# A change to a kernel

A Trainium2 kernel in raw Bass. Each change is traced through the code before it is run; then its result is given, and at the end why.

## The inputs

From the reference program:

~~~python
D_MODEL = 2048
BATCH = 1
SEQ = 256
DEPTH = 1
HEAD_DIM = 64
N_HEADS_SWA = 16
N_KV_SWA = 2
N_HEADS_FOX = 16
WINDOW = 128
BLOCK = 128
D_FF = 5632
CONV_WIDTH = 3
EPS = 1e-6
D_SWA = N_HEADS_SWA * HEAD_DIM
D_KV_SWA = N_KV_SWA * HEAD_DIM
D_FOX = N_HEADS_FOX * HEAD_DIM
D_MIX = D_SWA + D_FOX
D_IN = D_SWA + 2 * D_KV_SWA + 3 * D_FOX + N_HEADS_FOX
CTX_LEN = 256
GRID_W = 64
N_Q_HEADS = D_MODEL // (2 * HEAD_DIM)
N_KV_HEADS = N_Q_HEADS // 4
ATTN_WIDTH = N_Q_HEADS * HEAD_DIM
KV_WIDTH = N_KV_HEADS * HEAD_DIM
POOL_WINDOWS = (2, 4, 8, 16)
POOL_GROUPS = len(POOL_WINDOWS)
POOL_WIDTH = D_MODEL - ATTN_WIDTH
POOL_GROUP_DIM = POOL_WIDTH // POOL_GROUPS
MIX_WIDTH = ATTN_WIDTH + POOL_WIDTH
IN_WIDTH = ATTN_WIDTH + 2 * KV_WIDTH + POOL_WIDTH
D_FF_2 = 4 * D_MODEL
ROPE_BASE = 10000.0
N_MOD = 6
NEG_INF = -1e30
_drawn_inputs = setup_inputs
def setup_inputs(seed=0):
    out = dict(first_inputs(seed))
    for name, value in second_inputs(seed + 1).items():
        if name != "x":
            out[name + "_2"] = value
    return out
def setup_inputs(seed=0):
    import zlib
    import numpy as np
    out = dict(_drawn_inputs(seed))
    spreads = {}
    factors = {'conv_b': 3.515,
     'ctx_2': 6.005,
     'norm_attn_w_2': 8.0,
     'norm_mlp_w_2': 8.0,
     'b_ada_2': 2.928,
     'attn_sink_2': 8.0,
     'pool_scale_2': 4.858,
     'final_norm_w_2': 2.91}
    for name, (base, spread) in spreads.items():
        noise = np.random.default_rng([zlib.crc32(name.encode()), seed]).standard_normal(out[name].shape)
        drawn = base * np.exp(spread * noise) if base else spread * noise
        out[name] = __import__('jax').numpy.asarray(drawn.astype(out[name].dtype))
    for name, factor in factors.items():
        out[name] = (out[name] * factor).astype(out[name].dtype)
    return out
~~~

## The kernel

This version passes the check below. Parts that the changes do not touch are left out, as marked.

~~~python
from contextlib import ExitStack
import numpy as np
import concourse.bass as bass
from concourse import mybir
F32 = mybir.dt.float32
F32R = mybir.dt.float32r
ALU = mybir.AluOpType
ACT = mybir.ActivationFunctionType
AX_X = mybir.AxisListType.X
P = 128
TOK = 256
NB = TOK // P
D = 2048
KT = D // P
# ... lines 15 to 17 left out
N = 512
CK = N // P
LOADK = 4
STEPK = 2
# ... lines 22 to 25 left out
GV = N // 2
CT1 = FF1 // P
CTS = 2 * CT1
UPS1 = (8, 8, 6)
W_IN2 = 2560
Q2, K2, V2, U2 = 0, 1024, 1280, 1536
KV2 = 4
FF2 = 8192
GROUPS2 = 4
WINDOWS = (2, 4, 8, 16)
PG = 256
# ... lines 37 to 42 stand in the diff
NEG = -1e30
C_ID, C_QS, C_TRI, C_ONE, C_ALI, C_CAU, C_MASK, C_COS, C_SIN, C_END = 0, 128, 136, 264, 392, 776, 1160, 2184, 2312, 2440
SLOPES = 2.0 ** (-8.0 * np.arange(1, HEADS + 1) / HEADS)
PV = DH + 1
BIG = 3e38
PHASES = [("in1", 9, 4), ("out1", 4, 4), ("up1a", 8, 4), ("down1a", 4, 4), ("up1b", 8, 4), ("down1b", 4, 4),
          ("up1c", 6, 4), ("down1c", 4, 3), ("in2", 5, 4), ("out2", 4, 4), ("mlp2", 32, 4)]
FIRST_LOAD, FIRST_EVAC = {}, {}
# ... lines 51 to 58 left out
def constants():
# ... lines 60 to 72 left out
    for b in range(NB):
        q = b * P + p
        t[:, C_MASK + b * N:C_MASK + b * N + TOK] = np.where(np.abs(q - c) <= 128, 0.0, NEG)
        for rc, pos in enumerate((q // 64, q % 64)):
            ang = (pos.astype(np.float32) * freq[None, :]).astype(np.float32)
            for half in range(2):
                at = b * DH + rc * 32 + half * 16
                t[:, C_COS + at:C_COS + at + 16] = np.cos(ang)
                t[:, C_SIN + at:C_SIN + at + 16] = np.sin(ang) * (-1.0 if half == 0 else 1.0)
# ... lines 82 to 87 left out
def build(nc, a):
# ... lines 89 to 120 left out
    h_hi = place("h_hi", [P, KT, TOK], "h", dt=F32R)
    h_lo = place("h_lo", [P, KT, TOK], "h", 16 * KB_, F32R)
    a_hi = place("a_hi", [P, KT, TOK], "act", dt=F32R)
    a_lo = place("a_lo", [P, KT, TOK], "act", 16 * KB_, F32R)
# ... lines 125 to 168 left out
    ident, qscale = consts[:, 0:P], consts[:, P:P + 8]
# ... lines 170 to 172 left out
    premix = small("premix", [P, KT])
    convw = small("convw", [P, 4, CTS])
    bada = small("bada", [P, 96])
    adac = small("adac", [P, 8, KT])
    silu = small("silu", [P, 2, KT])
    comb = small("comb", [P, KT])
    combc = small("combc", [P, KT])
    ones_col = small("ones_col", [P, 1])
    ones_again = small("ones_again", [P, 1])
# ... lines 182 to 203 left out
    G = ctx.enter_context(nc.psum_tensor("G", [P, 4, N], F32))
    T = ctx.enter_context(nc.psum_tensor("T", [P, 4, N], F32))
    def sem(name):
        return ctx.enter_context(nc.semaphore(name))
    x_in = [sem(f"x_in{g}") for g in range(4)]
    pre_in, pre_turned, pre_ready, pre_hi = sem("pre_in"), sem("pre_turned"), sem("pre_ready"), sem("pre_hi")
    table_in, vec_in, vec2_in, misc_in = sem("table_in"), sem("vec_in"), sem("vec2_in"), sem("misc_in")
    raw_full = [sem(f"raw_full{i}") for i in range(8)]
    hi_ready, lo_ready, step_done = sem("hi_ready"), sem("lo_ready"), sem("step_done")
    bank_evac = sem("bank_evac")
    turned, up_read = sem("turned"), sem("up_read")
    base_ready, tap1, gelu_done, conv_used, a_first, a_ready = (
        sem("base_ready"), sem("tap1"), sem("gelu_done"), sem("conv_used"), sem("a_first"), sem("a_ready"))
    vec_turned, vec2_turned, cols_ready, cols2_ready, silu_e = (
        sem("vec_turned"), sem("vec2_turned"), sem("cols_ready"), sem("cols2_ready"), sem("silu_e"))
# ... lines 219 to 224 stand in the diff
    x_new, crossed, block_done = sem("x_new"), sem("crossed"), sem("block_done")
    vchain = sem("vchain")
    row_full, x_again, ctx_in, tab1_in, tab2_in, pool_in, final_in = (
        sem("row_full"), sem("x_again"), sem("ctx_in"), sem("tab1_in"), sem("tab2_in"), sem("pool_in"), sem("final_in"))
    y_zero, v_ones, va_ready, vb_ready, v2_ready = (
        sem("y_zero"), sem("v_ones"), sem("va_ready"), sem("vb_ready"), sem("v2_ready"))
    z_ready, e_ready, e1_ready, l_ready, lf_ready, c_done, c_ready = (
        sem("z_ready"), sem("e_ready"), sem("e1_ready"), sem("l_ready"), sem("lf_ready"), sem("c_done"), sem("c_ready"))
    qk_turned, qk_act, qk_dve = sem("qk_turned"), sem("qk_act"), sem("qk_dve")
    s_ready, es_in, masked, es_ready, p_ready, pt_turned, pt_act, pt_dve, pt_used, o_evac = (
        sem("s_ready"), sem("es_in"), sem("masked"), sem("es_ready"), sem("p_ready"), sem("pt_turned"),
        sem("pt_act"), sem("pt_dve"), sem("pt_used"), sem("o_evac"))
    dup_ready, rope_done, pooled_mm, pooled_ev = (
        sem("dup_ready"), sem("rope_done"), sem("pooled_mm"), sem("pooled_ev"))
    g_turned, g_copied, g_stored = sem("g_turned"), sem("g_copied"), sem("g_stored")
    out_ready, out_act, out_stored = sem("out_ready"), sem("out_act"), sem("out_stored")
    row_summed, row_added = sem("row_summed"), sem("row_added")
# ... lines 242 to 260 left out
    def bank(q):
        return T[:, q % 4, :]
# ... lines 263 to 268 left out
    def accs(q):
        if q == ADA_RUNS[ADA_LAST][0]:
            return [ada_acc5[:]]
        return [ada_third[:] if i == 2 else ada_acc[:, i] for i in ADA_ORDER[q][1]]
# ... lines 273 to 275 left out
    NARROW = 7
    def qk1(t, n=1):
        return qk1a[:, t:t + n, :] if t < 12 else qk1b[:, t - 12:t - 12 + n, :]
    def tt(pair):
        return T[:, 2 * pair:2 * pair + 2, :].rearrange("p a (j n) -> p (a j) n", n=TOK)
    block = ctx.enter_context(nc.Block())
    @block.sync
    def _(sp):
        def x_piece(g):
            sp.dma_start(x[:, :, g * N:g * N + N], tokens(a["x"])[:, :, g * N:g * N + N]).then_inc(x_in[g], 16)
        def load(l, src, d=0):
            for half in range(2):
                s = 2 * l + half
                if s >= 8:
                    sp.wait_ge(lo_ready, s - 7 + 2 * d)
                for k in range(2):
                    if len(src.shape) == 4:
                        dst, part = raw[:, s % 8, :, GV * k:GV * k + GV], src[:, STEPK * half:STEPK * half + STEPK, k, :]
                    else:
                        dst, part = raw[:, s % 8, k, 0:src.shape[2]], src[:, STEPK * half + k, :]
                    sp.dma_start(dst, part).then_inc(raw_full[s % 8], 16)
        def chunk(l, w, col, d=0, width=N, t0=0, loads=4):
            for k in range(loads):
                load(l + k, w[:, bass.ds(t0 + LOADK * k, LOADK), bass.ds(col, width)], d)
# ... lines 300 to 330 left out
        for k, col in enumerate((0, N, K2, U2, U2 + N)):
            chunk(l0 + 4 * k, w_in2, col)
# ... lines 333 to 336 left out
        with sp.Fori(0, GROUPS2) as g:
            for c in range(4):
                chunk(l0 + 4 * c, w_up2, g * (4 * N) + c * N, g * 32)
            for c in range(4):
                for k in range(4):
                    load(l0 + 16 + 4 * c + k,
                         w_down2[:, bass.ds(g * KT + LOADK * k, LOADK), c * N:c * N + N], g * 32)
        for b in range(NB):
            for half in range(2):
                cols = slice(half * 1024, half * 1024 + 1024)
                sp.wait_ge(out_ready, 2 * b + half + 1)
                sp.wait_ge(out_act, 2 * b + half + 1)
# ... lines 349 to 351 left out
    def _(pool):
# ... lines 353 to 369 left out
        def ada(run):
            q, first, count = ADA_RUNS[run]
            part, n = ADA_ORDER[q][0], ADA_BASE[run]
            def tile(t, half, wait):
                if wait is not None:
                    pool.wait_ge(ada_used, wait)
                pool.dma_start(ada_tiles(run)[:, half, :],
                               w_ada[:, bass.ds(t + first // 2, 1), part * D + half * ADA_HALF:part * D + (half + 1) * ADA_HALF]
                               .rearrange("p a n -> p (a n)")).then_inc(ada_full[half], 16)
# ... lines 379 to 399 left out
        pool.wait_ge(o_evac, 16)
        pool.wait_ge(squared, SQUARED["out1b"])
        load_row(a["post_mix_g"])
        pool.wait_ge(prep_turned, PREP["out1"] + UNITS)
        pool.dma_start(x[:], tokens(a["x"])).then_inc(x_again, 16)
        ada(2)
        ada(3)
        pool.wait_ge(x_new, X_NEW["up1"] + UNITS)
# ... lines 408 to 417 stand in the diff
        pool.wait_ge(h_ready, PREP["ctx"] + UNITS)
        pool.dma_start(tab2[:], a["table"][:, C_MASK:C_END]).then_inc(tab2_in, 16)
        pool.wait_ge(bank_evac, FIRST_EVAC["in2"] + 6)
        pool.memset(vx2[:], 1.0).then_inc(v_ones, 1)
        pool.wait_ge(bank_evac, FIRST_EVAC["out2"])
        pool.dma_start(pool_a[:], a["pool_table"].rearrange("p b (g t) -> p b g t", g=4)).then_inc(pool_in, 16)
        pool.dma_start(pool_w[:], a["pool_w_2"][0].rearrange("g (c p) d -> p g c d", p=P)).then_inc(pool_in, 16)
        pool.wait_ge(g_stored, 16)
# ... lines 426 to 436 left out
    def _(act):
        act.dma_start(consts[:], a["table"][:, C_ID:C_TRI]).then_inc(table_in, 16)
        act.dma_start(stage[0:KT, 6, :], a["pre_mix_g"][0].rearrange("(t p) -> t p", p=P)).then_inc(pre_in, 16)
# ... lines 440 to 451 left out
        def sqrt_table():
            act.activation(unused[:], ones_col[:], ACT.Sqrt)
# ... lines 454 to 458 left out
        def high(name, q, gain, hi, k0=0):
            act.wait_ge(prep_turned, PREP[name] + q + 1)
            if gain is None:
                ins = act.activation(pair_of(hi, q), bank(q), ACT.Copy)
            else:
                for j in range(2):
                    k = 2 * q + j
                    ins = act.activation(hi[:, k, :], bank(q)[:, TOK * j:TOK * j + TOK], ACT.Copy,
                                         scale=gain[:, k - k0:k - k0 + 1])
# ... lines 468 to 479 left out
        def hi(s, d=0, width=N):
# ... lines 481 to 483 left out
            act.activation(w_hi[:, s % 4, :, 0:width], raw[:, s % 8, :, 0:width],
# ... lines 485 to 489 left out
        def body(s, d=0, post=None, n=8):
            his(s + 3, 3, d)
            if post:
                post[0]()
            his(s + 6, 1, d)
            if post:
                post[1]()
            his(s + 7, n - 4, d)
        def evac(dst, parity, func=ACT.Copy, width=N, s=None, d=0, scaled=False):
            act.wait_ge(step_done, s + d)
            for b in range(NB):
                scale = rstdx[:, b:b + 1] if scaled else 1.0
                act.activation(dst(b), G[:, 2 * parity + b, 0:width], func, scale=scale).then_inc(bank_evac, 1)
        act.wait_ge(table_in, 16)
        act.activation(unused[:], ident[:, 0:1], ACT.Exp)
        act.wait_ge(pre_ready, 1)
        s0 = 2 * FIRST_LOAD["in1"]
# ... lines 507 to 534 left out
        s0 = 2 * FIRST_LOAD["in1"]
        def in1_evac(n):
            width = W_IN1 - 8 * N if n == NARROW else N
# ... lines 538 to 595 left out
        for j in range(HEADS):
# ... lines 597 to 599 left out
            act.activation(pt1[:, 2 * j % 4, :], T[:, 0, 0:3 * P], ACT.Copy).then_inc(pt_act, 1)
# ... lines 601 to 608 left out
        s0 = 2 * FIRST_LOAD["out1"]
# ... lines 610 to 673 left out
        def post1(u, tile, du=0, dt=0):
            def taps():
                act.wait_ge(turned, u + 1 + du)
                if u >= 1:
                    act.wait_ge(conv_used, u + du)
# ... lines 679 to 683 left out
            def gelu():
                act.wait_ge(up_read, u + 1 + du)
# ... lines 686 to 727 left out
        for g, n in zip("abc", UPS1):
            s0, u0 = 2 * FIRST_LOAD["up1" + g], UP0["up1" + g]
# ... lines 730 to 746 left out
            s0, per = 2 * FIRST_LOAD["down1" + g], 8 if n == 8 else 6
# ... lines 748 to 769 left out
        s0 = 2 * FIRST_LOAD["in2"]
# ... lines 771 to 777 left out
        for k, col in enumerate((0, N, K2, U2, U2 + N)):
# ... lines 779 to 812 left out
        for j in range(HEADS):
            for i in range(2):
# ... lines 815 to 818 left out
                act.activation(pt2[:, u % 4, :], T[:, i, :], ACT.Copy).then_inc(pt_act, 1)
            if j + 2 < HEADS:
                exps2(j + 2)
        for g in range(4):
            act.wait_ge(pooled_mm, g + 1)
            act.activation(pooled[:, 2 * g:2 * g + 2, :], G[:, g, :].rearrange("p (a n) -> p a n", a=2),
                           ACT.Copy).then_inc(pooled_ev, 1)
        s0 = 2 * FIRST_LOAD["out2"]
# ... lines 827 to 831 left out
        for c in range(4):
            if c == 0:
                his(s0 + 7, 4)
            else:
                if c == 3:
                    sqrt_table()
                body(s0 + 8 * c, n=7 if c == 3 else 8)
# ... lines 839 to 843 left out
        begin(2 * FIRST_LOAD["mlp2"], lambda q: high_shifted("up2", q, comb, adac[:, 3, :], h_hi))
        s0, u0 = 2 * FIRST_LOAD["mlp2"], UP0["mlp2"]
        def post2(u, du):
            def square():
                act.wait_ge(turned, u + 1 + du)
                act.wait_ge(a_ready, u + du)
                act.activation(conv[:], tt(0), ACT.Square).then_inc(up_read, 1)
            return square, lambda: None
        def group2(s, u, d, du, begun=False, last=False):
            for c in range(4):
                if c == 0 and begun:
                    his(s + 8, 3)
                else:
                    body(s + 8 * c, d, post2(u + c - 1, du) if c else None)
                up_evac(c, s + 8 * c + 8, d, ACT.Relu)
            for c in range(4):
                body(s + 32 + 8 * c, d, None if c else post2(u + 3, du))
                if last and c:
                    new_squares("final")(c - 1)
        group2(s0, u0, 0, 0, begun=True)
        with act.Fori(0, GROUPS2 - 2) as g:
            group2(s0 + 64, u0 + 4, g * 64, g * 4)
        group2(s0 + 64 * (GROUPS2 - 1), u0 + 4 * (GROUPS2 - 1), 0, 0, last=True)
# ... lines 867 to 876 left out
    def _(dve):
        chain = [0]
        def link(ins):
            chain[0] += 1
            ins.then_inc(vchain, 1)
            dve.wait_ge(vchain, chain[0])
        def lo(s, d=0, width=N):
# ... lines 884 to 886 left out
            dve.tensor_tensor(w_lo[:, s % 4, :, 0:width], raw[:, s % 8, :, 0:width],
                              w_hi[:, s % 4, :, 0:width].bitcast(F32), ALU.subtract).then_inc(lo_ready, 1)
# ... lines 889 to 891 left out
        def ada_op(run, k, d=0, dt=0):
            q, first, _ = ADA_RUNS[run]
            half, n = k % 2, ADA_BASE[run] + k
            dve.wait_ge(ada_full[half], 16 * (n // 2 + 1) + dt * 16)
            if n:
                dve.wait_ge(ada_used, n + d)
            for c, acc in enumerate(accs(q)):
                if first + k < 2 and run != ADA_LAST:
                    ins = dve.tensor_scalar(acc[:, half, :], ada_w[:, half, :], silu[:, c, 0:1], None, ALU.mult)
                else:
                    ins = dve.scalar_tensor_tensor(out=acc[:, half, :], in0=ada_tiles(run)[:, half, :],
                                                   scalar=silu[:, c, bass.ds(dt + (first + k) // 2, 1)],
                                                   in1=acc[:, half, :], op0=ALU.mult, op1=ALU.add)
            ins.then_inc(ada_used, 1)
        def first_finish(c):
            dve.wait_ge(ada_summed, c + 1)
            src = G[:, 3, 0:KT] if c else T[:, 3, 0:KT]
            dve.tensor_tensor(adac[:, 6 * c, :], src, bada[:, 0:KT], ALU.add).then_inc(first_read, 1)
            if c:
# ... lines 911 to 924 stand in the diff
            raw_sums = ssq[:, cols] if keep is None else keep
            link(dve.tensor_reduce(raw_sums, sums[:, :, parts], AX_X, ALU.add))
            dve.tensor_scalar(ssq[:, cols], raw_sums, 1.0 / width, EPS, ALU.mult, ALU.add).then_inc(mean_ready, 1)
            if meanwhile is not None:
                meanwhile()
            dve.wait_ge(root_ready, k + 1)
            dve.reciprocal(dst, ssq[:, 4 + at:4 + at + NB]).then_inc(rstd_ready, 1)
            dve.wait_ge(rstd_ready, k + 1)
# ... lines 933 to 939 left out
        def low(name, q, gain, hi, lo_out, k0=0):
            dve.wait_ge(prep_hi, PREP[name] + q + 1)
            if gain is None:
                ins = dve.tensor_tensor(pair_of(lo_out, q), bank(q), pair_of(hi, q).bitcast(F32), ALU.subtract)
            else:
                for j in range(2):
                    k = 2 * q + j
                    ins = dve.scalar_tensor_tensor(out=lo_out[:, k, :], in0=bank(q)[:, TOK * j:TOK * j + TOK],
                                                   scalar=gain[:, k - k0:k - k0 + 1], in1=hi[:, k, :].bitcast(F32),
# ... lines 949 to 953 left out
        dve.memset(ones_col[:], 1.0)
        dve.wait_ge(pre_turned, 1)
        dve.tensor_copy(premix[:], G[:, 3, 0:KT]).then_inc(pre_ready, 1)
        dve.wait_ge(pre_ready, 1)
        s0 = 2 * FIRST_LOAD["in1"]
        def first_low(q):
            low("in1", q, premix, h_hi, h_lo)
        def silu_columns():
# ... lines 962 to 964 left out
            link(dve.tensor_scalar(flat, flat, 1.0, None, ALU.add))
            link(dve.reciprocal(flat, flat))
            link(dve.tensor_tensor(flat, flat, gains[:, 0:32], ALU.mult))
        def in1_tile(k):
            half = k % 2
            dve.wait_ge(ada_full[half], 16 * (k // 2 + 1))
            for c in range(2):
                ins = dve.scalar_tensor_tensor(out=ada_acc[:, c, half, :], in0=ada_w[:, half, :],
                                               scalar=silu[:, c, k // 2:k // 2 + 1],
                                               in1=ada_acc[:, c, half, :], op0=ALU.mult, op1=ALU.add)
            ins.then_inc(ada_used, 1)
            dve.wait_ge(ada_used, k + 1)
# ... lines 977 to 981 left out
        dve.tensor_copy(gains[:], G[:, 3, P:P + 120]).then_inc(cols_ready, 1)
# ... lines 983 to 997 left out
        def first_vectors():
            dve.wait_ge(vec2_turned, 1)
            dve.tensor_copy(convw[:].rearrange("p a b -> p (a b)"), T[:, 1, 0:4 * CTS])
            dve.tensor_copy(bada[:], T[:, 2, 0:96]).then_inc(cols2_ready, 1)
# ... lines 1002 to 1006 left out
            dve.tensor_tensor(select[:], ident[:, 0:HEADS], ident[:, 32:32 + HEADS], ALU.add)
        def forget():
            dve.wait_ge(bank_evac, 2 * NARROW + 2)
            for b in range(NB):
                ins = dve.tensor_tensor(ct8[:, b, :], p1[:, b, FB:FB + HEADS], bforget[:], ALU.add)
# ... lines 1012 to 1015 left out
        def forget_exp():
            dve.wait_ge(e_ready, 1)
            dve.tensor_scalar(lf[:], lf[:], 1.0, None, ALU.add).then_inc(e1_ready, 1)
# ... lines 1019 to 1022 left out
        def forget_rows():
# ... lines 1024 to 1029 left out
            for c0, n in ((0, P), (P, TOK)):
                ins = dve.scalar_tensor_tensor(out=cT[32:48, c0:c0 + n], in0=T[32:48, 3, 0:n], scalar=-1 / SCALE,
# ... lines 1032 to 1052 left out
        def sinks(j, heads, sink):
            dve.wait_ge(masked, heads)
            dve.tensor_tensor(es[:, j % 4, :].rearrange("p (i k) -> p i k", k=NB),
                              nm[:, j % 4, :].rearrange("p (i k) -> p i k", k=NB),
                              sink.unsqueeze(2).broadcast_to([P, 2, NB]), ALU.add).then_inc(es_in, 1)
# ... lines 1058 to 1090 left out
        for j in range(HEADS):
# ... lines 1092 to 1094 left out
            dve.tensor_copy(pt1[:, (2 * j + 1) % 4, :], T[:, 1, 0:3 * P]).then_inc(pt_dve, 1)
# ... lines 1096 to 1110 left out
        s0 = 2 * FIRST_LOAD["out1"]
# ... lines 1112 to 1124 left out
        def weighed(c, b):
            dve.tensor_tensor(y[:, b, c * N:c * N + N], G[:, 2 * (c % 2) + b, :], row[:, c * N:c * N + N],
# ... lines 1127 to 1145 left out
        def residual(q, z=None):
            cols = slice(q * UCOLS, q * UCOLS + UCOLS)
            for b in range(NB):
                src = y[:, b, cols] if z is None else z(b)
                ins = dve.scalar_tensor_tensor(out=x[:, b, cols], in0=src, scalar=rstd[:, b:b + 1], in1=x[:, b, cols],
                                               op0=ALU.mult, op1=ALU.add)
            ins.then_inc(x_new, 1)
        def begin(s, rows, low):
# ... lines 1154 to 1165 left out
            rows(7)
            low(4)
            lo(s + 3)
            low(5)
            lo(s + 4)
            low(6)
            lo(s + 5)
            low(7)
# ... lines 1174 to 1183 stand in the diff
                    post[1]()
                elif not post or k >= 4:
                    left = n - k if not post else n - max(k, 4)
                    for _ in range(-(-len(adas) // left)):
                        ada_op(*adas.pop(0))
        def post1(u, tile, a_tile, du=0, dt=0):
            def taps():
                dve.wait_ge(base_ready, u + 1 + du)
                for tap in (1, 0):
                    k = 2 - tap
                    for j in range(CK):
                        t = (tile + j) if j < 2 else (CT1 + tile + j - 2)
                        ins = dve.scalar_tensor_tensor(out=conv[:, j, k:TOK], in0=tt(0)[:, j, 0:TOK - k],
                                                       scalar=convw[:, tap, bass.ds(t + dt, 1)], in1=conv[:, j, k:TOK],
                                                       op0=ALU.mult, op1=ALU.add)
                    if tap:
                        ins.then_inc(tap1, 1)
                        dve.wait_ge(tap1, u + 1 + du)
                ins.then_inc(up_read, 1)
            def product():
                hi, lo_ = (t[:, bass.ds(a_tile + dt, 2), :] for t in (a_hi, a_lo))
                dve.wait_ge(gelu_done, u + 1 + du)
                dve.tensor_tensor(prod[:], conv[:, 0:2, :], conv[:, 2:4, :], ALU.mult).then_inc(conv_used, 1)
                dve.wait_ge(conv_used, u + 1 + du)
                dve.tensor_copy(hi, prod[:]).then_inc(a_first, 1)
                dve.wait_ge(a_first, u + 1 + du)
                dve.tensor_tensor(lo_, prod[:], hi.bitcast(F32), ALU.subtract).then_inc(a_ready, 1)
            return taps, product
        def down_evac(c, e, d=0):
            dve.wait_ge(step_done, e + d)
            for b in range(NB):
                dve.tensor_tensor(y[:, b, c * N:c * N + N], y[:, b, c * N:c * N + N], G[:, 2 * (c % 2) + b, :],
                                  ALU.add).then_inc(bank_evac, 1)
# ... lines 1217 to 1226 left out
        def cross(c, b, z):
            link(dve.tensor_tensor_reduce(out=conv[:, 0:2, :].rearrange("p a b -> p (a b)"), in0=z, in1=x[:, b, c * N:c * N + N],
                                          scale=2.0, scalar=0.0, op0=ALU.mult, op1=ALU.add,
                                          accum_out=dots[:, 1, b, c:c + 1]))
        def down_body(s, c):
# ... lines 1232 to 1238 left out
            elif c == 2:
# ... lines 1240 to 1242 left out
                dve.tensor_copy(grow[:], T[0:16, 3, 0:P]).then_inc(g_copied, 1)
# ... lines 1244 to 1247 left out
                los(s + 4, 2)
                times_row(2)
                lo(s + 6)
                for q in range(UNITS):
                    ctx_scale(q)
                lo(s + 7)
        ctx_scale = scale_rows(cx, cx, lambda q, b: rstdc[:, b:b + 1])
        def combine(dst, norm, part):
# ... lines 1256 to 1269 stand in the diff
                dve.wait_ge(y_zero, 1)
            if n == 8:
                with dve.Fori(0, n - 1) as i:
                    body(s0 + 8, i * 8, post1(u0, tile, 0, i, i * 2),
                         adas=[(run_up, first + k, i * each, i * (each // 2)) for k in range(each)])
            else:
                for c in range(1, n):
                    body(s0 + 8 * c, 0, post1(u0 + c - 1, tile + 2 * c - 2, 2 * c - 2),
                         adas=[(run_up, first + each * (c - 1) + k) for k in range(each)])
            tile += 2 * n
            s0, per = 2 * FIRST_LOAD["down1" + g], 8 if n == 8 else 6
            for c in range(4):
                if n == 6 and c:
# ... lines 1283 to 1293 stand in the diff
            else:
                dve.wait_ge(step_done, 2 * FIRST_LOAD["in2"])
            dve.tensor_tensor(y[:, b, 3 * N:4 * N], y[:, b, 3 * N:4 * N], G[:, 2 + b, :], ALU.add).then_inc(bank_evac, 1)
            dve.wait_ge(bank_evac, FIRST_EVAC["in2"] - NB + b + 1)
            dve.tensor_tensor(u_buf[:, b, :], y[:, b, 3 * N:4 * N], row[:, 3 * N:4 * N], ALU.mult).then_inc(crossed, 1)
            dve.wait_ge(crossed, 3 + b + 1)
            cross(3, b, u_buf[:, b, :])
        root("y2", rstd[:, 0:NB])
        dve.wait_ge(squared, SQUARED["in2"])
        r = rstd[:, 0:NB]
        link(dve.tensor_reduce(sums[:], dots[:].rearrange("p k b c -> p (k b) c"), AX_X, ALU.add))
        for more in (sums[:, NB:2 * NB], xx[:]):
            for b in range(NB):
                ins = dve.scalar_tensor_tensor(out=sums[:, b:b + 1], in0=sums[:, b:b + 1], scalar=r[:, b:b + 1],
                                               in1=more[:, b:b + 1], op0=ALU.mult, op1=ALU.add)
            link(ins)
# ... lines 1310 to 1321 left out
        def rotate(b, first, heads, done):
            cols = slice(DH * first, DH * (first + heads))
# ... lines 1324 to 1326 left out
            for s in range(2):
                ins = dve.tensor_tensor(rot5[:, :, :, s, :], qk5[:, :, :, 1 - s, :],
                                        sin[:, b, :, s, :].unsqueeze(1).broadcast_to([P, heads, 2, 16]), ALU.mult)
            link(ins)
            link(dve.tensor_tensor(qk, qk, cos[:, b, :].unsqueeze(1).broadcast_to([P, heads, DH]), ALU.mult))
            dve.tensor_tensor(qk, qk, rot[:, 0:heads, :], ALU.add).then_inc(rope_done, 1)
# ... lines 1333 to 1337 left out
        s0 = 2 * FIRST_LOAD["in2"]
# ... lines 1339 to 1358 left out
        def masks2(j):
            t, k = j // 2, j % 2
            dve.wait_ge(s_ready, HEADS + j + 1)
            for i in range(2):
# ... lines 1363 to 1366 left out
                dve.tensor_tensor_reduce(out=sm2[:, u % 4, :], in0=G[:, u % 4, :], in1=tab2[:, MASK2 + N * k:MASK2 + N * k + N],
                                         scale=-SCALE, scalar=nsink[:, 1, h:h + 1], op0=ALU.add, op1=ALU.min,
# ... lines 1369 to 1381 left out
        s0 = 2 * FIRST_LOAD["out2"]
# ... lines 1383 to 1387 left out
        for c in range(4):
# ... lines 1389 to 1394 left out
            if c < 3:
# ... lines 1396 to 1399 left out
                dve.tensor_tensor(x[:, :, cols], x[:, :, cols], y[:, :, cols], ALU.add).then_inc(x_new, 1)
            else:
                combine(comb, NORM_M, 4)
                for b in range(NB):
# ... lines 1404 to 1409 left out
                    dve.tensor_tensor(x[:, b, cols], x[:, b, cols], y[:, b, cols], ALU.add).then_inc(x_new, 1)
# ... lines 1411 to 1413 left out
        def post2(u, c, du):
            def split():
                dve.wait_ge(up_read, u + 1 + du)
                dve.tensor_copy(a_hi[:, 4 * c:4 * c + 4, :], conv[:]).then_inc(a_first, 1)
                dve.wait_ge(a_first, u + 1 + du)
# ... lines 1419 to 1421 left out
        def group2(s, u, d, du, first=0, dk=0, dt=0, begun=False, last=False):
            for c in range(4):
                body(s + 8 * c, d, post2(u + c - 1, c - 1, du) if c else None,
                     adas=[(ADA_LAST, first + 2 * c + k, dk, dt) for k in range(2)], k0=5 if begun and c == 0 else 0)
            if begun:
                dve.wait_ge(y_zero, 3)
            for c in range(4):
                body(s + 32 + 8 * c, d, None if c else post2(u + 3, 3, du))
# ... lines 1430 to 1439 left out
                else:
                    gated(c)
                    for b in range(NB):
# ... lines 1443 to 1448 left out
                        dve.tensor_tensor(x[:, b, cols], x[:, b, cols], y[:, b, cols], ALU.add).then_inc(x_new, 1)
                        dve.wait_ge(x_new, X_NEW["final"] + 3 + b + 1)
                        weighed_out(cols, slice(b, b + 1))
        def gated(c):
            cols = slice(c * N, c * N + N)
            link(dve.tensor_tensor(y[:, :, cols], y[:, :, cols], row[:, cols].unsqueeze(1).broadcast_to([P, NB, N]), ALU.mult))
            ins = dve.tensor_tensor(x[:, :, cols], x[:, :, cols], y[:, :, cols], ALU.add)
# ... lines 1456 to 1458 left out
            else:
                link(ins)
# ... lines 1461 to 1466 left out
        def g_row(half):
            dve.wait_ge(row_full, 64)
            dve.wait_ge(row_summed, half + 1)
            for c in (2 * half, 2 * half + 1):
                ins = dve.tensor_tensor(row[:, c * N:c * N + N], row[:, c * N:c * N + N], T[:, 2 + c % 2, :], ALU.add)
            ins.then_inc(row_added, 1)
            dve.wait_ge(row_added, half + 1)
        s0, u0 = 2 * FIRST_LOAD["mlp2"], UP0["mlp2"]
        dve.wait_ge(y_zero, 2)
        group2(s0, u0, 0, 0, begun=True)
        with dve.Fori(0, GROUPS2 - 2) as g:
            group2(s0 + 64, u0 + 4, g * 64, g * 4, 8, g * 8, g * 4)
        group2(s0 + 64 * (GROUPS2 - 1), u0 + 4 * (GROUPS2 - 1), 0, 0, 8 * (GROUPS2 - 1), last=True)
# ... lines 1480 to 1485 left out
    def _(pe):
        def step(s, parity, acts, kt, first, last, ready=None, d=0, width=N):
            pe.wait_ge(hi_ready, s + 1 + d)
            pe.wait_ge(lo_ready, s + 1 + d)
            if ready is not None:
                pe.wait_ge(*ready)
            for j in range(STEPK):
                wh, wl = w_hi[:, s % 4, j, 0:width], w_lo[:, s % 4, j, 0:width]
                for n, (hi, lo) in enumerate(acts):
                    for b in range(NB):
                        out = G[:, 2 * (parity if n == 0 else 1) + b, 0:width]
                        ah, al = hi[:, kt + j, b * P:b * P + P], lo[:, kt + j, b * P:b * P + P]
                        f, l = first and j == 0, last and j == STEPK - 1
                        pe.matmul(out, ah, wh, start=f, stop=False)
# ... lines 1500 to 1509 stand in the diff
        H, A = [(h_hi, h_lo)], [(a_hi, a_lo)]
        def turn(name, src, q):
            if name in NORMED:
                if name != "up2":
                    pe.wait_ge(xn_act, NORMED[name] + q + 1)
                pe.wait_ge(xn_dve, NORMED[name] + q + 1)
            if name == "up1":
# ... lines 1517 to 1521 left out
            for j in range(2):
                for b in range(NB):
                    mm = pe.transpose(bank(q)[:, TOK * j + b * P:TOK * j + b * P + P],
                                      src[:, b, (2 * q + j) * P:(2 * q + j + 1) * P], ident)
            mm.then_inc(prep_turned, 1)
        def turns(name, src, first=0, last=UNITS):
            for q in range(first, last):
                turn(name, src, q)
        def begin(name, src, s, parity, ready):
            turns(name, src, 0, 3)
            steps(s, 0, 1, parity, H, ready)
            turns(name, src, 3, 5)
            steps(s, 1, 2, parity, H, ready)
            turns(name, src, 5, 7)
            steps(s, 2, 3, parity, H, ready)
            turns(name, src, 7, 8)
        def last_steps(s, acts, kt, ready):
            for k in range(2):
                pe.wait_ge(hi_ready, s + k + 1)
                pe.wait_ge(lo_ready, s + k + 1)
                pe.wait_ge(*ready(kt // STEPK + k))
            for b in range(NB):
                for k in range(2):
                    for j in range(STEPK):
                        wh, wl = w_hi[:, (s + k) % 4, j, :], w_lo[:, (s + k) % 4, j, :]
                        hi, lo = acts
                        ah, al = (t[:, kt + STEPK * k + j, b * P:b * P + P] for t in (hi, lo))
                        last = k == 1 and j == STEPK - 1
                        pe.matmul(G[:, 2 + b, :], ah, wh, start=False, stop=False)
                        pe.matmul(G[:, 2 + b, :], ah, wl, start=False, stop=False)
                        mm = pe.matmul(G[:, 2 + b, :], al, wh, start=False, stop=last)
                    if b == 1:
# ... lines 1554 to 1574 stand in the diff
        pe.wait_ge(table_in, 16)
        keep_busy(2)
        turns("in1", x, 0, 1)
        pe.wait_ge(pre_in, 16)
        pe.transpose(G[:, 3, 0:KT], stage[0:KT, 6, :], ident[0:KT, 0:KT]).then_inc(pre_turned, 1)
        turns("in1", x, 1, 4)
        pe.wait_ge(pre_ready, 1)
        pe.wait_ge(vec_in, 16 * 9)
        pe.transpose(G[:, 3, P:P + 120], stage[0:120, 0, :], ident[0:120, 0:120]).then_inc(vec_turned, 1)
        keep_busy(6)
        s0, r = 2 * FIRST_LOAD["in1"], prepped("in1")
        steps(s0, 0, 2, 0, H, r)
        turns("in1", x, 4, 6)
        steps(s0, 2, 3, 0, H, r)
        turns("in1", x, 6, 8)
        steps(s0, 3, 8, 0, H, r)
# ... lines 1591 to 1593 left out
        def turn1_qk(g):
# ... lines 1595 to 1601 left out
            for j, col in enumerate(QK[4 * g:4 * g + 4]):
                for b in range(NB):
                    src = p1[:, b, col:col + P] if col >= 0 else dup1[:, b, -1 - col].rearrange("p a d -> p (a d)")
                    mm = pe.transpose(tt(g % 2)[:, j, b * P:b * P + P], src, ident)
            mm.then_inc(qk_turned, 1)
        def in1_steps(n, k0, k1):
            steps(s0 + 8 * n, k0, k1, n % 2, H, r, 2 * (n - 1), width=W_IN1 - 8 * N if n == NARROW else N)
        in1_steps(1, 0, 3)
        pe.wait_ge(vec2_in, 16 * 5)
        for k in range(4):
            pe.transpose(T[:, 1, k * CTS:(k + 1) * CTS], stage[0:CTS, 1 + k, :], ident[0:CTS, 0:CTS])
        pe.transpose(T[:, 2, 0:96], stage[0:96, 5, :], ident[0:96, 0:96]).then_inc(vec2_turned, 1)
# ... lines 1614 to 1618 left out
        def scores1(j):
# ... lines 1620 to 1625 left out
            if j >= 8:
                for n in (2 * j, 2 * j + 1):
                    h = n - HEADS
                    pe.matmul(G[:, (n + 2) % 4, 0:3 * P], select[:, h:h + 1].broadcast_to([P, P]), cT[:], start=True, stop=False)
            for blk, (c0, w) in enumerate(((0, P), (P, 2 * P))):
                for i in range(2):
# ... lines 1632 to 1635 left out
                    mm = pe.matmul(G[:, (n + 2) % 4, c0:c0 + w], qk1(q)[rows, 0, P * blk:P * blk + P], qk1(k)[rows, 0, 0:w],
                                   start=j < 8, stop=j < 8 or blk == NB - 1)
            mm.then_inc(s_ready, 1)
# ... lines 1639 to 1644 left out
        pe.matmul(T[0:48, 3, 0:TOK], lf48[:, 0, :], tab1[:, TRI:TRI + TOK], start=True, stop=False)
        pe.matmul(T[0:48, 3, P:TOK], lf48[:, 1, :], tab1[:, TRI:TRI + P], start=False, stop=True).then_inc(c_done, 1)
# ... lines 1647 to 1650 left out
        def turn_p(n, src, width):
            pe.wait_ge(p_ready, n + 1)
            for c in range(width // P):
                mm = pe.transpose(T[:, n % 2, P * c:P * c + P], src[:, P * c:P * c + P], ident)
            mm.then_inc(pt_turned, 1)
# ... lines 1656 to 1661 left out
        def pv1(j):
# ... lines 1663 to 1672 left out
            for i in range(2):
                n = 2 * j + i
                v = n // 8 if n < HEADS else 2 + n - HEADS
                out = T[:, 2 + j % 2, 2 * PV * i:2 * PV * i + 2 * PV]
# ... lines 1677 to 1705 left out
        s0, e0, r = 2 * FIRST_LOAD["out1"], FIRST_EVAC["out1"], prepped("out1")
        steps(s0, 0, 1, 0, H, r)
        turns("out1", o1, 4, 6)
        steps(s0, 1, 2, 0, H, r)
        turns("out1", o1, 6, 8)
        steps(s0, 2, 8, 0, H, r)
        pe.wait_ge(ada_col, 1)
        steps(s0 + 8, 0, 8, 1, H, r)
        steps(s0 + 16, 0, 8, 0, H, r, e0 + 2)
        steps(s0 + 24, 0, 6, 1, H, r, e0 + 4)
        last_steps(s0 + 30, H[0], 12, r)
        def turn_up(u, e, d=0, du=0, de=0):
            pe.wait_ge(bank_evac, e + de)
            if u >= 1:
                pe.wait_ge(up_read, u + du)
            for j in range(CK):
# ... lines 1722 to 1760 stand in the diff
        begin("in2", y, s0, 0, r)
        steps(s0, 3, 8, 0, H, r)
        for q in range(UNITS):
            turn("ctx", cx, q)
            step(s0 + 8 + q, 1, H, STEPK * q, q == 0, q == 7, None)
        pe.wait_ge(bank_evac, e0 + 4)
        for k in range(8):
            step(s0 + 16 + k, 0, H + A, STEPK * k, k == 0, k == 7, (h_ready, PREP["ctx"] + k + 1))
        def turn_qk(g):
# ... lines 1770 to 1772 left out
            for j in range(4):
                for b in range(NB):
# ... lines 1775 to 1780 left out
                    mm = pe.transpose(out, src, ident)
            mm.then_inc(qk_turned, 1)
        steps(s0 + 24, 0, 8, 0, H, r, e0 + 6)
# ... lines 1784 to 1786 left out
        steps(s0 + 32, 0, 4, 1, H, r, e0 + 8)
# ... lines 1788 to 1790 left out
        steps(s0 + 32, 4, 8, 1, H, r)
        pe.wait_ge(bank_evac, e0 + 10)
# ... lines 1793 to 1795 left out
        def scores2(j):
# ... lines 1797 to 1801 left out
            for i in range(2):
                rows = slice(DH * i, DH * i + DH)
                mm = pe.matmul(G[:, (2 * j + i) % 4, :], q2t[rows, t, P * blk:P * blk + P], k2t[rows, t // 2, :],
                               start=True, stop=True)
            mm.then_inc(s_ready, 1)
# ... lines 1807 to 1812 left out
        def pv2(j):
# ... lines 1814 to 1816 left out
            for i in range(2):
# ... lines 1818 to 1820 left out
                for c in range(4):
                    mm = pe.matmul(T[:, 2 + t % 2, at_:at_ + PV], pt2[:, u % 4, P * c:P * c + P], vx2[:, c, t // 2, :],
                                   start=c == 0, stop=c == 3)
                mm.then_inc(pt_used, 1)
# ... lines 1825 to 1827 left out
        for g in range(4):
            for c in range(2):
                for b in range(NB):
                    mm = pe.matmul(G[:, g, TOK * c:TOK * c + TOK], p2[:, b, U2 + PG * g + P * c:U2 + PG * g + P * c + P],
                                   pool_a[:, b, g, :], start=b == 0, stop=b == NB - 1)
            mm.then_inc(pooled_mm, 1)
# ... lines 1834 to 1836 left out
        def mix(q):
            g = q - 4
            pe.wait_ge(h_ready, PREP["out2"] + q - 3)
            for dt in range(2):
                for c in range(2):
                    mm = pe.matmul(bank(q)[:, TOK * dt:TOK * dt + TOK], pool_w[:, g, c, P * dt:P * dt + P], pooled[:, 2 * g + c, :],
                                   start=c == 0, stop=c == 1)
            mm.then_inc(prep_turned, 1)
        s0, e0, r = 2 * FIRST_LOAD["out2"], FIRST_EVAC["out2"], prepped("out2")
# ... lines 1846 to 1854 left out
        def row_sum(half):
            pe.wait_ge(ada_used, ADA_END[ADA_RUNS[ADA_LAST][0]])
            if half:
                pe.wait_ge(row_added, half)
            for c in range(2):
                mm = pe.matmul(T[:, 2 + c, :], ones_col[:].broadcast_to([P, P]), ada_acc5[:, half, c * N:c * N + N],
                               start=True, stop=True)
            mm.then_inc(row_summed, 1)
        s0, e0, u0, r = 2 * FIRST_LOAD["mlp2"], FIRST_EVAC["mlp2"], UP0["mlp2"], prepped("up2")
        def group2(s, e, u, d=0, de=0, du=0, begun=2, last=False):
            def ready(k):
# ... lines 1866 to 1882 left out
        group2(s0, e0, u0, begun=3)
# ... lines 1884 to 1905 left out
~~~

## The check

Each version is built for the chip and then run in the instruction-level simulator with its race detector on. The run must end, and the outputs must be finite and agree with the reference within bounds. A version can fail by a data race, a semaphore race, a deadlock, NaN or inf, wrong values, a read of memory that it has not written, or a refusal by the build. The simulator fills memory that was never written with NaN and refuses most reads of bytes that still belong to an earlier tile. The race detector takes semaphore waits and drains, with what follows from them, as order. Queue order serves between TensorE's matmuls and transposes, except in the row-tile case below; on another engine it does not order a compute instruction's write after an earlier compute instruction's read, whatever the distance. It also counts as data races, when nothing orders them, two engines on one PSUM bank and 32-partition quadrant, reads included; two matmuls from different row tiles of one tiling mode into one bank and quadrant; and two Pool instructions in which different Q7 cores both read or both write the same 16 partitions, the cores being counted from each operand's start partition. A wait on an engine's compute instruction covers its earlier compute instructions. Most reads of SBUF or PSUM bytes last written under another tensor's name are refused, padding included.

## Change 1, to the kernel above

~~~diff
--- before.py
+++ after.py
@@ -37,6 +37,7 @@
 ADA_HALF = 1024
 ADA_ORDER = ((0, (0, 1)), (3, (2,)), (1, (0, 1)), (4, (2,)), (2, (0,)), (5, (0,)))
 ADA_RUNS = ((0, 0, 32), (2, 0, 2), (2, 2, 12), (1, 0, 2), (1, 2, 30), (2, 14, 16), (2, 30, 2), (3, 0, 32), (4, 0, 16), (4, 16, 16), (5, 0, 32))
+ADA_SUMS = ((1, 0), (2, 0), (2, 1), (3, 0), (4, 0))
 ADA_LAST = len(ADA_RUNS) - 1
 ADA_BASE = [sum(r[2] for r in ADA_RUNS[:n]) for n in range(len(ADA_RUNS))]
 ADA_END = [max(b + r[2] for b, r in zip(ADA_BASE, ADA_RUNS) if r[0] == q) for q in range(len(ADA_ORDER))]
@@ -219,6 +220,7 @@
     ada_full = [sem("ada_full0"), sem("ada_full1")]
     ada_used, ada_summed, ada_col, ada_zero, first_read = (
         sem("ada_used"), sem("ada_summed"), sem("ada_col"), sem("ada_zero"), sem("first_read"))
+    ada_turned, ada_folded = sem("ada_turned"), sem("ada_folded")
     squared, mean_ready, root_ready, rstd_ready = sem("squared"), sem("mean_ready"), sem("root_ready"), sem("rstd_ready")
     xn_act, xn_dve, prep_turned, tmp_act, tmp_dve, prep_hi, h_ready = (
         sem("xn_act"), sem("xn_dve"), sem("prep_turned"), sem("tmp_act"), sem("tmp_dve"), sem("prep_hi"), sem("h_ready"))
@@ -408,10 +410,10 @@
         pool.memset(y[:], 0.0).then_inc(y_zero, 1)
         for run in range(4, 9):
             ada(run)
-        pool.wait_ge(ada_col, 4)
+        pool.wait_ge(ada_col, 5)
         load_row(a["post_ffn_g"])
         ada(9)
-        pool.wait_ge(ada_col, 5)
+        pool.wait_ge(ada_col, 6)
         pool.dma_start(cx, tokens(a["ctx_2"])).then_inc(ctx_in, 16)
         pool.wait_ge(g_copied, 1)
         pool.dma_start(ada_rows.rearrange("r (t p) -> t (r p)", p=P), grow[:]).then_inc(g_stored, 16)
@@ -911,14 +913,17 @@
                 dve.memset(ones_again[:], 1.0).then_inc(ada_col, 1)
                 dve.wait_ge(ada_col, 1)
                 dve.wait_ge(first_read, 2)
-        def ada_finish(q):
-            dve.wait_ge(ada_summed, q + 2)
-            part, bufs = ADA_ORDER[q]
-            dve.tensor_tensor(adac[:, part, :], T[:, 3, 0:KT], bada[:, KT * part:KT * part + KT], ALU.add)
-            if len(bufs) == 2:
-                dve.tensor_tensor(adac[:, 6 + part, :], T[:, 3, KT:2 * KT], bada[:, KT * part:KT * part + KT], ALU.add)
-            dve.memset(ones_again[:], 1.0).then_inc(ada_col, 1)
-            dve.wait_ge(ada_col, q + 1)
+        def ada_fold(v, half):
+            q, c = ADA_SUMS[v]
+            part = ADA_ORDER[q][0]
+            col = adac[:, part + 6 * c, 8 * half:8 * half + 8]
+            dve.wait_ge(ada_turned, 2 * v + half + 1)
+            dve.tensor_reduce(col, T[:, 2:4, :].rearrange("p a (t n) -> p (a t) n", n=P), AX_X, ALU.add).then_inc(ada_folded, 1)
+            if half:
+                dve.wait_ge(ada_folded, 2 * v + 2)
+                link(dve.tensor_tensor(adac[:, part + 6 * c, :], adac[:, part + 6 * c, :], bada[:, KT * part:KT * part + KT], ALU.add))
+                dve.memset(ones_again[:], 1.0).then_inc(ada_col, 1)
+                dve.wait_ge(ada_col, v + 2)
         def root(name, dst, width=D, at=0, parts=slice(0, 4), keep=None, sums=sq, meanwhile=None):
             k, cols = STAT[name], slice(at, at + NB)
             dve.wait_ge(squared, SQUARED[name])
@@ -1174,10 +1179,12 @@
             lo(s + 6)
             lo(s + 7)
         begin(2 * FIRST_LOAD["up1a"], residual, lambda q: low("up1", q, gains[:, PRE_FFN:], h_hi, h_lo))
-        def body(s, d=0, post=None, n=8, adas=(), k0=0):
+        def body(s, d=0, post=None, n=8, adas=(), k0=0, fold=None):
             adas = list(adas)
             for k in range(k0, n):
                 lo(s + 3 + k, d)
+                if fold is not None and k in (4, 6):
+                    ada_fold(fold, k // 6)
                 if post and k == 2:
                     post[0]()
                 elif post and k == 3:
@@ -1256,14 +1263,12 @@
             link(dve.tensor_scalar(dst[:], adac[:, part, :], 1.0, None, ALU.add))
             link(dve.tensor_tensor(dst[:], dst[:], gains[:, norm:norm + KT], ALU.mult))
         tile = 0
-        for g, n, run_up, run_down, fin_up, fin_down in (("a", 8, 4, 5, None, 1), ("b", 8, 7, 8, 2, 3),
-                                                         ("c", 6, 9, None, None, 4)):
+        for g, n, run_up, run_down, fold_up, fold_down in (("a", 8, 4, 5, None, {1: 0}), ("b", 8, 7, 8, 1, {1: 2, 2: 3}),
+                                                           ("c", 6, 9, None, 4, {})):
             s0, u0 = 2 * FIRST_LOAD["up1" + g], UP0["up1" + g]
             first, each = {"a": (2, 4), "b": (4, 4), "c": (1, 3)}[g]
             begun = {"a": [(3, 0), (3, 1)], "b": [(6, 0), (6, 1)], "c": []}[g]
-            body(s0, adas=begun + [(run_up, k) for k in range(first)], k0=5 if g == "a" else 0)
-            if fin_up is not None:
-                ada_finish(fin_up)
+            body(s0, adas=begun + [(run_up, k) for k in range(first)], k0=5 if g == "a" else 0, fold=fold_up)
             if g == "a":
                 root("up1", rstdx[:], keep=xx[:])
                 link(dve.tensor_scalar(xx[:], xx[:], D * EPS, None, ALU.add))
@@ -1283,11 +1288,9 @@
                     down_body(s0 + per * c, c)
                 else:
                     body(s0 + per * c, 0, post1(u0 + n - 1, tile - 2, 2 * n - 2) if c == 0 else None, per,
-                         adas=[(run_down, 4 * c + k) for k in range(4)] if run_down is not None else ())
+                         adas=[(run_down, 4 * c + k) for k in range(4)] if run_down is not None else (), fold=fold_down.get(c))
                 if n == 8 or c < 3:
                     down_evac(c, s0 + per * c + per)
-                if c == 0 and fin_down is not None:
-                    ada_finish(fin_down)
         for b in range(NB):
             if b == 0:
                 dve.wait_ge(block_done, 2)
@@ -1500,10 +1503,12 @@
                         pe.matmul(out, ah, wl, start=False, stop=False)
                         mm = pe.matmul(out, al, wh, start=False, stop=l)
             mm.then_inc(step_done, 1)
-        def steps(s, k0, k1, parity, acts, ready, e=None, d=0, de=0, per=8, width=N):
+        def steps(s, k0, k1, parity, acts, ready, e=None, d=0, de=0, per=8, width=N, fold=None):
             if k0 == 0 and e is not None and not (isinstance(e, int) and e <= 0):
                 pe.wait_ge(bank_evac, e + de)
             for k in range(k0, k1):
+                if fold is not None and k in (4, 6):
+                    ada_turn(fold, k // 6)
                 step(s + k, parity, acts, STEPK * k, k == 0, k == per - 1, ready(k), d, width)
         def prepped(name):
             return lambda k: (h_ready, PREP[name] + k + 1)
@@ -1554,21 +1559,22 @@
                         mm.then_inc(step_done, 1)
                 if b == 0:
                     mm.then_inc(block_done, 1)
-        def ada_part(q, c, out):
-            for t in range(KT):
-                mm = pe.matmul(out[:, t:t + 1], accs(q)[c][:, t // 8, (t % 8) * P:(t % 8 + 1) * P],
-                               ones_col[:], start=True, stop=True)
-            if q == 0 or c == len(accs(q)) - 1:
-                mm.then_inc(ada_summed, 1)
-        def ada_sum(q):
-            pe.wait_ge(ada_used, ADA_END[q])
-            if q >= 1:
-                pe.wait_ge(ada_col, q)
-            for c in range(len(accs(q))):
-                ada_part(q, c, T[:, 3, KT * c:KT * c + KT])
+        def ada_turn(v, half):
+            q, c = ADA_SUMS[v]
+            if half == 0:
+                pe.wait_ge(ada_used, ADA_END[q])
+                pe.wait_ge(ada_col, v + 1)
+            else:
+                pe.wait_ge(ada_folded, 2 * v + 1)
+            for t in range(8):
+                mm = pe.transpose(T[:, 2 + t // 4, (t % 4) * P:(t % 4 + 1) * P], accs(q)[c][:, half, t * P:t * P + P], ident)
+            mm.then_inc(ada_turned, 1)
         def first_sum(c):
             pe.wait_ge(ada_used, ADA_END[0])
-            ada_part(0, c, G[:, 3, 0:KT] if c else T[:, 3, 0:KT])
+            out = G[:, 3, 0:KT] if c else T[:, 3, 0:KT]
+            for t in range(KT):
+                mm = pe.matmul(out[:, t:t + 1], accs(0)[c][:, t // 8, (t % 8) * P:(t % 8 + 1) * P], ones_col[:], start=True, stop=True)
+            mm.then_inc(ada_summed, 1)
         def keep_busy(n):
             for _ in range(n):
                 pe.transpose(G[:, 2, 0:P], ident, ident)
@@ -1722,39 +1728,36 @@
                 for b in range(NB):
                     mm = pe.transpose(tt(0)[:, j, b * P:b * P + P], u_buf[:, b, P * j:P * j + P], ident)
             mm.then_inc(turned, 1)
-        for g, n, fin_up, fin_down in (("a", 8, None, 1), ("b", 8, 2, 3), ("c", 6, None, 4)):
+        for g, n, fold_up, fold_down in (("a", 8, None, {1: 0}), ("b", 8, 1, {1: 2, 2: 3}), ("c", 6, 4, {})):
             s0, e0, u0, r = 2 * FIRST_LOAD["up1" + g], FIRST_EVAC["up1" + g], UP0["up1" + g], prepped("up1")
             sd, ed = 2 * FIRST_LOAD["down1" + g], FIRST_EVAC["down1" + g]
             per = 8 if n == 8 else 6
             def ready(k, u0=u0):
                 return a_ready, u0 + k + 1
-            def up_pair(s, e, u, d, de, du, tail=False, finish=None, begun=2):
+            def up_pair(s, e, u, d, de, du, tail=False, fold=None, begun=2):
                 for c in range(2):
-                    steps(s + 8 * c, 2 if c else begun, 8, c, H, r, d=d)
+                    steps(s + 8 * c, 2 if c else begun, 8, c, H, r, d=d, fold=None if c else fold)
                     if tail and c == 1:
                         steps(sd, 0, 2, 0, A, ready, ed - 2, per=per)
                     else:
                         steps(s + 8 * c + 8, 0, 2, 1 - c, H, r, e + 2 * c, d, de)
                     turn_up(u + c, e + 2 * c + 2, d, du, de)
-                    if c == 0 and finish is not None:
-                        ada_sum(finish)
             if g == "a":
                 begin("up1", x, s0, 0, r)
-                up_pair(s0, e0, u0, 0, 0, 0, finish=fin_up, begun=3)
+                up_pair(s0, e0, u0, 0, 0, 0, fold=fold_up, begun=3)
             else:
                 steps(s0, 0, 2, 0, H, r, e0 - 2)
-                up_pair(s0, e0, u0, 0, 0, 0, finish=fin_up)
+                up_pair(s0, e0, u0, 0, 0, 0, fold=fold_up)
             with pe.Fori(0, n // 2 - 2) as i:
                 up_pair(s0 + 16, e0 + 4, u0 + 2, i * 16, i * 4, i * 2)
             up_pair(s0 + 8 * n - 16, e0 + 2 * n - 4, u0 + n - 2, 0, 0, 0, tail=True)
             for c in range(4):
-                steps(sd + per * c, 2 if c == 0 else 0, 4 if n == 6 and c == 3 else per, c % 2, A, ready, ed + 2 * (c - 1), per=per)
+                steps(sd + per * c, 2 if c == 0 else 0, 4 if n == 6 and c == 3 else per, c % 2, A, ready, ed + 2 * (c - 1), per=per,
+                      fold=fold_down.get(c))
                 if n == 6 and c == 3:
                     last_steps(sd + 22, A[0], 8, ready)
-                if c == 0 and fin_down is not None:
-                    ada_sum(fin_down)
                 if c == 1 and g == "c":
-                    pe.wait_ge(ada_col, 5)
+                    pe.wait_ge(ada_col, 6)
                     pe.transpose(T[0:KT, 3, 0:P], adac[:, 2, :], ident).then_inc(g_turned, 1)
         pe.wait_ge(g_copied, 1)
         s0, e0, r = 2 * FIRST_LOAD["in2"], FIRST_EVAC["in2"], prepped("in2")
~~~

### Trace

1. Hunks in order.
 - `ADA_SUMS` is new: five pairs (q, c).
 - Semaphores `ada_turned` and `ada_folded` are new.
 - Pool waits on `ada_col` go from 4 to 5 and from 5 to 6.
 - `ada_finish` becomes `ada_fold`: a DVE reduce over T banks 2 and 3 into `adac`, then the bias add and the `ada_col` increment.
 - DVE `body` gains `fold`, taken at k = 4 and 6.
 - The DVE group table replaces finishes by `fold_up` and `fold_down`; the two `ada_finish` calls go.
 - PE `steps` gains `fold` at k = 4 and 6.
 - `ada_part` and `ada_sum` become `ada_turn`, eight transposes into T banks 2 and 3; `first_sum` is written out in full.
 - The PE group table and `up_pair` carry the folds; PE's late wait on `ada_col` goes from 5 to 6.

2. Values. Is the new sum the old one? The old matmul put into column t, partition m, the sum over partitions k of `acc[k, t // 8, (t % 8) * P + m]`. The new transpose puts that 128 by 128 block, turned, at `T[:, 2 + t // 4, (t % 4) * P:...]`, so partition m holds the values over k along the free axis. `"p a (t n) -> p (a t) n"` gives [128, 8, 128], and the reduce over X gives [128, 8] for `8 * half:8 * half + 8`. Half 0 fills columns 0 to 7 and half 1 columns 8 to 15. The target `part + 6 * c` is 3, 1, 7, 4, 2 for v = 0..4, all inside `adac` [P, 8, KT]. The values agree.

3. Legality. Each transpose writes 512 bytes per partition inside one 2 KiB bank; four fill bank 2 and four fill bank 3. The DVE instruction has one PSUM tensor input and an SBUF output, which the Trainium skill's PSUM page allows for VectorE. `ident` comes from `consts`, already used for the other transposes.

4. `first_sum`: `mm.then_inc(ada_summed, 1)` follows the loop, once per call, as the old `q == 0` branch gave it. `first_finish` waits `c + 1`. This closes.

5. Banks 2 and 3 between halves. Can PE overwrite them while DVE reads? For v = 0, half 0 brings `ada_folded` to 1, and PE's half 1 waits `2 * v + 1` = 1. Half 1 of v ends with `ada_col` = v + 2; half 0 of v + 1 waits `ada_col` at v + 2. Meanwhile `turn_up` writes `tt(0)`, banks 0 and 1, and steps write G. The bias add waits `ada_folded` at 2v + 2, which covers both half writes, and `link` orders it before the `ones_again` memset. No race shows here.

6. Counts of `ada_col`: 1 from `first_finish`, then 2, 3, 4, 5, 6 for v = 0..4. Pool's former value 4 stood for q = 3; now v = 3 gives 5. Its former 5 stood for q = 4; now v = 4 gives 6. The renumbering is consistent.

7. Counts of `ada_used` that `ada_turn` needs. Run lengths 32, 2, 12, 2, 30, 16, 2, 32, 16, 16, 32 give bases 0, 32, 34, 46, 48, 78, 94, 96, 128, 144, 160. `ADA_END` for q = 1 is 48 + 30 = 78; q = 2: 94 + 2 = 96; q = 3: 96 + 32 = 128; q = 4: 144 + 16 = 160.

8. v = 0, in down1a, c = 1. Group a does run 4: 2 operations in the first chunk, then 7 times 4, total 30, so `ada_used` has reached 78. PE's half 0 can start. Next, does the interleaving hang? DVE at k = 4 issues `lo(s + 7)`, then waits for the turn. The four `w_lo` slots let that split follow step s + 3, and PE issues the turn after step s + 3 and before s + 4. At k = 6 DVE has split s + 9, needing a slot freed by step s + 5, which PE issues before half 1. No cycle.

9. v = 1, in up1b's first chunk. The list is (6,0), (6,1), (7,0)..(7,3), six operations over eight k. At k = 0, `-(-6 // 8)` = 1 runs (6,0); at k = 1 (6,1) brings the count to 96. The fold comes at k = 4, so PE's wait for 96 is met. Run 7 writes `ada_third`, whose v = 0 was folded before. PE's c = 0 loop starts at k = 2, so both 4 and 6 are visited.

10. v = 2 and 3, in down1b, c = 1 and 2. q = 2 stood at 96; q = 3 has 4 + 28 = 32 operations, giving 128 before down1b. Run 8 rewrites `ada_acc` buffer 0 from c = 0, after DVE itself waited for v = 1's turns; v = 2 reads buffer 1, and v = 3 reads `ada_third`. Both waits are met. Run 8 adds 16: `ada_used` = 144 at the end of down1b.

11. v = 4. Both tables name it as `fold_up` of group c: DVE `("c", 6, 9, None, 4, {})`, PE `("c", 6, 4, {})`. Is run 9 finished when the first chunk of up1c reaches k = 4? With `first, each` = (1, 3) and `begun` empty, that body carries only `(9, 0)`. At k = 0 it runs, waiting `ada_used` at 144 and bringing 145. At k = 4 DVE splits s + 7 and enters `ada_fold(4, 0)`, which waits `ada_turned` at 2 * 4 + 0 + 1 = 9; eight increments exist so far.

12. On PE, `up_pair(s0, ..., fold=4)` reaches k = 4 and calls `ada_turn(4, 0)`: `pe.wait_ge(ada_used, ADA_END[4])`, which is 160. The missing fifteen come from (9,1)..(9,15), in `for c in range(1, n): body(...)`, 5 times 3, all later in the same DVE stream. Could another instruction supply them? `ada_op` waits `ada_used` at exactly `ADA_BASE[run] + k`, so (9,0) starts from 144 and every count is tied to its tile; run 10 is later still, in group2. The `ada_col` condition, 5, is met by v = 3, so only 160 is unmet.

13. The wait closes into a cycle: DVE stands on `ada_turned` 9, PE stands on `ada_used` 160, and the operations that raise it stand behind DVE's wait. No timing removes this. The old code finished q = 4 in down1c, after all of up1c. Pool's `ada(9)` loads do not help, because the consumer is blocked.

14. Weighing. Folds 0 to 3 order their banks and accumulators through `ada_used`, `ada_turned`, `ada_folded` and `ada_col`, and no earlier fault was found. Fold 4 is placed before its input can be complete, on every schedule. The expected end is a hang in the first chunk of up1c, with PE waiting for 160 at 145.

Verdict before the run: it deadlocks (chance of passing: 3 in 100).

### Result

The version deadlocked.

~~~text
DeadlockException: Deadlock detected!
simulate(): machine quiescent with 12 timeline(s) still parked — deadlock:
  Core 0: DVE waits for PE, PE waits for DVE.
  The program has branches, so an instruction said to be still to come may never run.
  Core 0: DVE is stuck at I-7484 (TensorReduce, kernel.py:921): ada_turned (Sem144) is 8 and must be >= 9. PE I-14145 (Matmult, kernel.py:1570) would add 1, but comes 8 instructions after I-14137, where PE is stuck; 1 more instruction would add to it.
  Core 0: PE is stuck at I-14137 (EventSemaphore, just before kernel.py:1570): ada_used (Sem139) is 145 and must be >= 160. DVE I-7526 (TensorScalarPtr, kernel.py:904) would add 1, but comes 25 instructions after I-7484, where DVE is stuck; 38 more instructions would add to it.
  Core 0: SP is stuck at I-20394 (FusedRegOps, just before kernel.py:298): lo_read
~~~

## Trying a fix

Steps 11 to 13 found it: DVE's fold 4 waits for `ada_turned` 9 at 8, and PE's turn for `ada_used` 160 at 145. Run 9 ends in up1c, so fold 4 belongs in down1c's first chunk, whose six steps need both halves by k = 5.

~~~diff
--- before.py
+++ after.py
@@ -1184,6 +1184,6 @@
             for k in range(k0, n):
                 lo(s + 3 + k, d)
-                if fold is not None and k in (4, 6):
-                    ada_fold(fold, k // 6)
+                if fold is not None and k in (4, 5):
+                    ada_fold(fold, k // 5)
                 if post and k == 2:
                     post[0]()
@@ -1265,5 +1265,5 @@
         tile = 0
         for g, n, run_up, run_down, fold_up, fold_down in (("a", 8, 4, 5, None, {1: 0}), ("b", 8, 7, 8, 1, {1: 2, 2: 3}),
-                                                           ("c", 6, 9, None, 4, {})):
+                                                           ("c", 6, 9, None, None, {0: 4})):
             s0, u0 = 2 * FIRST_LOAD["up1" + g], UP0["up1" + g]
             first, each = {"a": (2, 4), "b": (4, 4), "c": (1, 3)}[g]
@@ -1508,6 +1508,6 @@
                 pe.wait_ge(bank_evac, e + de)
             for k in range(k0, k1):
-                if fold is not None and k in (4, 6):
-                    ada_turn(fold, k // 6)
+                if fold is not None and k in (4, 5):
+                    ada_turn(fold, k // 5)
                 step(s + k, parity, acts, STEPK * k, k == 0, k == per - 1, ready(k), d, width)
         def prepped(name):
@@ -1729,5 +1729,5 @@
                     mm = pe.transpose(tt(0)[:, j, b * P:b * P + P], u_buf[:, b, P * j:P * j + P], ident)
             mm.then_inc(turned, 1)
-        for g, n, fold_up, fold_down in (("a", 8, None, {1: 0}), ("b", 8, 1, {1: 2, 2: 3}), ("c", 6, 4, {})):
+        for g, n, fold_up, fold_down in (("a", 8, None, {1: 0}), ("b", 8, 1, {1: 2, 2: 3}), ("c", 6, None, {0: 4})):
             s0, e0, u0, r = 2 * FIRST_LOAD["up1" + g], FIRST_EVAC["up1" + g], UP0["up1" + g], prepped("up1")
             sd, ed = 2 * FIRST_LOAD["down1" + g], FIRST_EVAC["down1" + g]
~~~

Run 9 reaches 160 before down1c, and k = 4 and 5 exist in chunks of six and of eight. DVE's split of s + 8 needs step s + 4, which PE issues before half 1, so no new cycle forms. `ada_col` reaches 6 before PE's transpose in chunk 1. The remaining risk is that Pool may load `cx` before chunk 0's evacuation, over bytes whose placement is not printed. A pass is likely. Chance of passing: 85 in 100.

The patched version passed the check.

The run confirms that fold 4 completes from `down1c`'s first chunk and that folds 0 to 3 pass at k = 4 and 5; the version was not run on a chip. The patch cures the fault. It gives up fold 4's place in `up1c` and one step between the halves of every fold. The `cx` risk did not show in the check. The hunks were not tested singly.

## Why change 1 failed

The rule comes from the code: each engine runs its own stream in order, and a wait holds what follows. A threshold that only later operations of the waiting engine can raise, directly or through another engine's wait, is therefore never met. Before the change, `ada_sum(4)` and `ada_finish(4)` stood after `down1c`'s first chunk, behind all of run 9. A chip would hang too (not run); the Trainium skill's page on debugging hangs lists an unsatisfiable set of semaphore waits as a cause.

The trace in hindsight. The trace's forecast was right, and by the real cause; steps 11 to 13 decided it. The recounted bases, ends (78, 96, 128, 160) and fold targets (3, 1, 7, 4, 2) hold. The message's one plus 38 further DVE additions match 15 from run 9 and 24 printed in `group2`.

The failing run settles that folds 0 to 3 complete without hanging, since `ada_turned` stood at 8 with DVE already in fold 4. Their freedom from races at k = 4 and 6 was not shown to the end of a run; the patched version has them at 4 and 5, and passed there. Step 8's slot argument, reused in step 11 and in the try for s + 8 and step s + 4, rests partly on the left-out waits of `lo`.

To carry over. When a handshake is moved to another point of a schedule, and the operations that raise its threshold share an engine with one of its waits, count those issued before that wait and compare the count with the threshold, even where it is another engine that waits for the threshold; check also that the loop trip count reaches every k at which the handshake is placed.
